# A change to a kernel

A Trainium2 kernel in Tile for eight cores. Each change is traced through the code before it is run; then its result is given, and at the end why.

## The inputs

From the reference program:

~~~python
D_MODEL = 1024
BATCH = 1
SEQ = 1024
DEPTH = 2
A_HEADS = 8
A_HEAD_DIM = 64
A_WIDTH = A_HEADS * A_HEAD_DIM
IDX_HEADS = 8
IDX_DIM = 64
TOPK_MAX = 256
Q_BLOCK = 128
REL_BUCKETS = 32
REL_MAX_DIST = 128
B_HEADS = 4
B_KEY_DIM = 64
B_VAL_DIM = 128
B_KEY_WIDTH = B_HEADS * B_KEY_DIM
B_VAL_WIDTH = B_HEADS * B_VAL_DIM
GATE_RANK = 16
GATE_NORMALIZER = 16.0
GLA_CHUNK = 64
LRU_WIDTH = D_MODEL
LRU_BLOCKS = 4
LRU_BLOCK_DIM = LRU_WIDTH // LRU_BLOCKS
CONV_WIDTH = 4
LRU_C = 8.0
EPS = 1e-6
N_EVEN = (DEPTH + 1) // 2
N_ODD = DEPTH // 2
EVEN_SPLIT_SIZES = (
    A_WIDTH, A_WIDTH, A_WIDTH, A_WIDTH,
    IDX_HEADS * IDX_DIM, IDX_DIM, IDX_HEADS,
    B_KEY_WIDTH, B_KEY_WIDTH, B_VAL_WIDTH,
    B_VAL_WIDTH, GATE_RANK,
)
EVEN_IN = sum(EVEN_SPLIT_SIZES)
MIX_WIDTH_EVEN = A_WIDTH + B_VAL_WIDTH
kernel_name = "hybrid_dsa_gla_rglru_sandwich"
_drawn_inputs = setup_float32
def setup_float32(seed: int = 0) -> dict:
    key = jax.random.key(0)
    ks = jax.random.split(key, 20)
    f32 = jnp.float32
    def nrm(k, shape, scale):
        return jax.random.normal(k, shape, f32) * scale
    u = jax.random.uniform(ks[16], (N_ODD, LRU_WIDTH), f32, 0.9, 0.999)
    a0 = u ** (1.0 / LRU_C)
    return {
        'x': nrm(ks[0], (BATCH, SEQ, D_MODEL), 1.0),
        'rel_bias': nrm(ks[1], (REL_BUCKETS, A_HEADS), 0.2),
        'pre_norm': 1.0 + nrm(ks[2], (DEPTH, D_MODEL), 0.05),
        'post_norm': 1.0 + nrm(ks[3], (DEPTH, D_MODEL), 0.05),
        'even_w_in': nrm(ks[4], (N_EVEN, D_MODEL, EVEN_IN), D_MODEL ** -0.5),
        'even_gate_w2': nrm(ks[5], (N_EVEN, GATE_RANK, B_KEY_WIDTH), GATE_RANK ** -0.5),
        'even_gate_b2': nrm(ks[6], (N_EVEN, B_KEY_WIDTH), 0.1),
        'even_w_out': nrm(ks[7], (N_EVEN, MIX_WIDTH_EVEN, D_MODEL), MIX_WIDTH_EVEN ** -0.5),
        'odd_w_in': nrm(ks[8], (N_ODD, D_MODEL, 2 * LRU_WIDTH), D_MODEL ** -0.5),
        'odd_conv_w': nrm(ks[9], (N_ODD, CONV_WIDTH, LRU_WIDTH), CONV_WIDTH ** -0.5),
        'odd_conv_b': nrm(ks[10], (N_ODD, LRU_WIDTH), 0.02),
        'odd_w_a': nrm(ks[11], (N_ODD, LRU_BLOCKS, LRU_BLOCK_DIM, LRU_BLOCK_DIM), LRU_BLOCK_DIM ** -0.5),
        'odd_b_a': nrm(ks[12], (N_ODD, LRU_WIDTH), 0.02),
        'odd_w_x': nrm(ks[13], (N_ODD, LRU_BLOCKS, LRU_BLOCK_DIM, LRU_BLOCK_DIM), LRU_BLOCK_DIM ** -0.5),
        'odd_b_x': nrm(ks[14], (N_ODD, LRU_WIDTH), 0.02),
        'odd_lambda': jnp.log(a0) - jnp.log1p(-a0),
        'odd_w_out': nrm(ks[15], (N_ODD, LRU_WIDTH, D_MODEL), LRU_WIDTH ** -0.5),
    }
def setup_float32(seed=0):
    import zlib
    import numpy as np
    out = dict(_drawn_inputs(seed))
    spreads = {}
    factors = {'rel_bias': 3.087, 'odd_b_a': 22.387, 'odd_b_x': 8.0}
    for name, (base, spread) in spreads.items():
        noise = np.random.default_rng([zlib.crc32(name.encode()), seed]).standard_normal(out[name].shape)
        drawn = base * np.exp(spread * noise) if base else spread * noise
        out[name] = __import__('jax').numpy.asarray(drawn.astype(out[name].dtype))
    for name, factor in factors.items():
        out[name] = (out[name] * factor).astype(out[name].dtype)
    return out
def setup_inputs():
    return {k: jnp.asarray(v).astype(jnp.bfloat16) for k, v in setup_float32(0).items()}
~~~

## The kernel

This version passes the check below. Parts that the changes do not touch are left out, as marked.

~~~python
import contextlib
import math
import numpy as np
import ml_dtypes
import concourse.bass as bass
from concourse import mybir
dt = mybir.dt
A = mybir.AluOpType
F = mybir.ActivationFunctionType
X = mybir.AxisListType.X
BF, FP = dt.bfloat16, dt.float32
GROUPS = [list(range(8))]
# ... lines 13 to 23 left out
def _consts():
# ... lines 25 to 28 left out
    ident = np.eye(128, dtype=np.float32).astype(bf)
# ... lines 30 to 45 left out
    pm = (np.arange(8)[None, :] < np.arange(8)[:, None]).astype(np.float32)
    return cmask, ident, u, oneh.astype(bf), pm
def kernel(tc, ins, outs):
# ... lines 49 to 58 left out
    pid_pool = nc.gpsimd.partition_id()
    pid_dve = nc.vector.partition_id()
# ... lines 61 to 64 left out
    with es:
# ... lines 66 to 71 left out
        def T(shape, dtype, name, **k):
            return P.tile(shape, dtype, name=name, **k)
        def L(shape, dtype, name, **k):
            return stage[0].tile(shape, dtype, name=name, **k)
        es0 = contextlib.ExitStack()
        stage[0] = es0.enter_context(tc.sbuf_pool(name="layer0", bufs=1))
        def big(name):
            return PS.tile([128, 1024], FP, name=name, tag="big", bufs=2)
        def sm(name, shape=(128, 512), dtype=FP):
            return PS.tile(list(shape), dtype, name=name, tag="sm", bufs=4)
        def after(load, inst):
            tc.add_manual_dep(load.ins, inst.ins.name,
                              mybir.DependencyInfo(mybir.DependencyClass.Sync, mybir.DependencyReason.DATA), reason="load order")
        def behind(inst, first):
            tc.add_manual_dep(inst.ins, first.ins.name,
                              mybir.DependencyInfo(mybir.DependencyClass.NoSync, mybir.DependencyReason.DATA), reason="issue order")
        def load(dst, src):
            return nc.sync.dma_start(out=dst, in_=src)
        def wsl(lo, hi):
            return w_in[0, :, lo:hi].rearrange("(k p) f -> p k f", p=128)
        x = T([128, 1024], BF, "x")
        load(x[:], x_d[0, :, :])
        ident = T([128, 128], BF, "ident")
        load(ident[:], ident_d[:, :])
        prm = T([56, 128], BF, "prm")
        load(prm[0:16, :], ins["pre_norm"][:, :].rearrange("l (k p) -> (l k) p", p=128))
        w_ik = L([128, 8, 72], BF, "w_ik")
        load(w_ik[:], wsl(2560, 2632))
        w_lr = L([128, 8, 16], BF, "w_lr")
        load(w_lr[:], wsl(4168, 4184))
        w2 = L([17, 256], BF, "w2")
        load(w2[0:16, :], ins["even_gate_w2"][0, :, :])
        load(w2[16:17, :], ins["even_gate_b2"][0:1, :])
        load(prm[16:24, :], ins["odd_lambda"][0, :].rearrange("(k p) -> k p", p=128))
        load(prm[24:56, :], ins["odd_conv_w"][0].rearrange("j (k p) -> (j k) p", p=128))
        WQ = T([128, 8, 1024], BF, "WQ", tag="WQ")
        load(WQ[:, :, 512:1024], wsl(2048, 2560))
        usb = L([128, 258], FP, "usb")
        load(usb[:], u_d[:, :])
        pm = T([128, 8], FP, "pm")
        load(pm[:], pm_d[bass.ds(pid_sp, 1), :].partition_broadcast(128))
        relb = L([32, 8], BF, "relb")
        load(relb[:], ins["rel_bias"][:, :])
        oneh = L([32, 384], BF, "oneh")
        load(oneh[:], oneh_d[:, :])
        flip = L([128, 128], BF, "flip")
        load(flip[:], flip_d[:, :])
        cmask = L([128, 1024], BF, "cmask", tag="cm")
        load(cmask[:], cmask_d[:, bass.ds(1024 - pid_sp * 128, 1024)])
        ones1 = T([1, 128], BF, "ones1")
        nc.gpsimd.memset(ones1[:], 1.0)
        mhalf = T([128, 1], FP, "mhalf")
        nc.gpsimd.memset(mhalf[:], -0.5)
        junk = T([128, 1024], BF, "junk")
        onec = T([128, 1], FP, "onec")
        nc.gpsimd.memset(onec[:], 1.0)
        wt = T([128, 512], BF, "wt")
        nc.vector.memset(wt[:], 0.0)
        def warm(n, size=128):
# ... lines 131 to 136 stand in the diff
            r = T([128, ss.shape[1]], FP, name + "r")
            nc.gpsimd.tensor_scalar(out=v[:], in0=ss[:], scalar1=1.0 / n, scalar2=1e-6, op0=A.mult, op1=A.add)
            last_pow[0] = nc.gpsimd.tensor_tensor(out=r[:], in0=v[:], in1=mhalf[:].to_broadcast(list(ss.shape)), op=A.pow)
            return r
        def rstd2(src, name, scale=1.0):
            sa = T([128, 2], FP, name + "s")
            nc.scalar.activation(junk[:, 0:512], src[:, 0:512], F.Square, scale=scale / 32.0, accum_out=sa[:, 0:1])
            nc.vector.tensor_tensor_reduce(out=junk[:, 512:1024], in0=src[:, 512:1024], in1=src[:, 512:1024], scale=scale * scale / 1024.0, scalar=0.0,
                                           op0=A.mult, op1=A.add, accum_out=sa[:, 1:2])
            v = T([128, 1], FP, name + "v")
            rr = T([128, 1], FP, name + "r")
            nc.gpsimd.tensor_scalar(out=v[:], in0=sa[:, 0:1], scalar1=sa[:, 1:2], scalar2=1e-6, op0=A.add, op1=A.add)
            last_pow[0] = nc.gpsimd.tensor_tensor(out=rr[:], in0=v[:], in1=mhalf[:], op=A.pow)
            return rr
        def transposed(src, wcol, name):
            dst = T([128, 8, 128], BF, name, tag=name)
            for hf in range(2):
                pt = sm("pt" + name, (128, 4, 128), BF)
                for q in range(4):
                    k = hf * 4 + q
                    nc.tensor.transpose(pt[:, q, :], src[:, k * 128:(k + 1) * 128], ident[:])
                if hf == 0:
                    nc.vector.tensor_tensor(out=dst[:, 0:4, :], in0=pt[:], in1=wcol[:, 0:4].unsqueeze(2).to_broadcast([128, 4, 128]), op=A.mult)
                else:
                    for q in range(4):
                        nc.scalar.activation(dst[:, 4 + q, :], pt[:, q, :], F.Copy, scale=wcol[:, 4 + q:5 + q])
            return dst
        streams = iter(range(100))
        def allgather(dst, src):
            with tc.high_priority(), tc.collective(replica_groups=GROUPS, shared_outs=[dst], sems=1, stream=next(streams)) as cc:
                (r,) = cc.sems
                inc = cc.remote_dma_broadcast_einops(dst, src, remote_sem=r, repeat="R p f -> S p R f")
                cc.wait_inc(r, inc, acquire=[dst])
        r0 = rstd2(x, "r0")
        pow0 = last_pow[0]
        warm(5, 512)
        pprm = sm("pprm", (128, 16), BF)
        nc.tensor.transpose(pprm[:], prm[0:16, :], ident[0:16, 0:16])
        npre = T([128, 2, 8], FP, "npre")
        nc.vector.tensor_copy(npre[:].rearrange("p a b -> p (a b)"), pprm[:])
        xT = transposed(x, npre[:, 0, :], "xT")
        warm(4)
        pik = sm("pik")
        for k in range(8):
            nc.tensor.matmul(pik[:, 0:72], lhsT=xT[:, k, :], rhs=w_ik[:, k, :], start=(k == 0), stop=(k == 7))
        plr = sm("plr", (128, 16))
        for k in range(8):
            nc.tensor.matmul(plr[:], lhsT=xT[:, k, :], rhs=w_lr[:, k, :], start=(k == 0), stop=(k == 7))
        lr = T([128, 17], BF, "lr")
        nc.gpsimd.memset(lr[:, 16:17], 1.0)
        nc.scalar.activation(lr[:, 0:16], plr[:], F.Copy, scale=r0[:])
# ... lines 188 to 219 left out
        xnT = transposed(xn0, npre[:, 0, :], "hT")
# ... lines 221 to 235 left out
        nc.scalar.copy(Gsb[:], pG[:])
        cd = T([128, 32, 128], BF, "cd")
        for j in range(4):
            for g in range(2):
                i0 = j * 8 + g * 4
                cdi = nc.gpsimd.tensor_tensor(out=cd[:, i0:i0 + 4, :], in0=ident[:].unsqueeze(1).to_broadcast([128, 4, 128]),
                                        in1=prmT[:, 24 + i0:28 + i0].unsqueeze(2).to_broadcast([128, 4, 128]), op=A.mult)
        WK = T([128, 8, 1024], BF, "WK", tag="WK")
        ld_k = load(WK[:, :, 0:512], wsl(512, 1024))
        after(ld_k, dg0)
        load(WQ[:, :, 0:512], wsl(0, 512))
        Gd = DR.tile([8, 384], BF, name="Gd")
        load(Gd[:], Gsb[:])
        load(WK[:, :, 512:1024], wsl(1024, 1536))
        Tr = L([128, 8, 256], BF, "Tr")
        gap = Gd[:]
        load(Tr[:], bass.AP(tensor=gap.tensor, offset=gap.offset, ap=[[1, 128], [384, 8], [1, 256]]))
        warm(10)
        psc = big("psc")
        rls = {}
        def acc(h, hf):
            nc.tensor.matmul(psc[:, hf * 512:(hf + 1) * 512], lhsT=dg[:, h, :], rhs=rls[hf, h][:],
                             start=(h == 0), stop=(h == 7))
        amax2 = T([128, 2], FP, "amax2")
        def accs(u):
            hf, h2 = u
            acc(2 * h2, hf)
            acc(2 * h2 + 1, hf)
            if h2 == 3:
                nc.vector.tensor_reduce(out=amax2[:, hf:hf + 1], in_=psc[:, hf * 512:(hf + 1) * 512], axis=X, op=A.max, apply_absolute_value=True)
        units = [(hf, h2) for hf in range(2) for h2 in range(4)]
        for n, (hf, h2) in enumerate(units):
            for par in range(2):
                h = 2 * h2 + par
                pil = sm("pil")
                nc.tensor.matmul(pil[:], lhsT=iqT[:, par, h2, :], rhs=ikT[:, hf * 4:hf * 4 + 4, :], start=True, stop=True)
                rl = W2.tile([128, 512], BF, name="rl", tag="rl", bufs=4)
                rls[hf, h] = rl
                if par == 0:
                    nc.scalar.activation(rl[:], pil[:], F.Relu)
# ... lines 276 to 278 left out
                accs(units[n - 1])
        accs(units[-1])
        rn = T([128, 1], FP, "rn")
        nc.vector.tensor_scalar(out=rn[:], in0=amax2[:, 0:1], scalar1=amax2[:, 1:2], scalar2=1e-12, op0=A.max, op1=A.max)
        nc.vector.reciprocal(rn[:], rn[:])
        nc.vector.tensor_scalar(out=rn[:], in0=rn[:], scalar1=0.49, scalar2=None, op0=A.mult)
        s32 = L([128, 1024], FP, "s32")
        sbf = L([128, 1024], BF, "sbf")
# ... lines 287 to 295 stand in the diff
        junk2 = L([128, 1024], BF, "junk2", tag="ikT")
        for i in range(N_BISECT):
            dl = 2.0 ** -(i + 2)
            tlo = T([128, 1], FP, f"tlo{i}")
            thi = T([128, 1], FP, f"thi{i}")
            tl_ = nc.gpsimd.tensor_scalar(out=tlo[:], in0=thr[:], scalar1=-dl, scalar2=None, op0=A.add)
            if i == 0:
                behind(tl_, pow0)
            nc.gpsimd.tensor_scalar(out=thi[:], in0=thr[:], scalar1=dl, scalar2=None, op0=A.add)
            nc.vector.tensor_scalar(out=junk2[:], in0=sbf[:], scalar1=thr[:], scalar2=0.5 - TOPK, op0=A.is_ge, op1=A.add, accum_out=gcnt[:])
# ... lines 306 to 311 left out
        nc.vector.tensor_scalar(out=hi[:], in0=thr[:], scalar1=hw, scalar2=None, op0=A.add)
        nc.gpsimd.tensor_scalar(out=lo[:], in0=thr[:], scalar1=-hw, scalar2=None, op0=A.add)
        nc.vector.tensor_scalar(out=junk2[:], in0=sbf[:], scalar1=hi[:], scalar2=0.0, op0=A.is_ge, op1=A.add, accum_out=cnt[:])
        cand = L([128, 1024], FP, "cand")
        nc.vector.scalar_tensor_tensor(out=cand[:], in0=junk2[:], scalar=NEG, in1=s32[:], op0=A.mult, op1=A.add)
# ... lines 317 to 319 left out
        nc.gpsimd.tensor_scalar(out=kk[:], in0=cnt[:], scalar1=-1.0, scalar2=TOPK, op0=A.mult, op1=A.add)
# ... lines 321 to 323 left out
        nc.gpsimd.tensor_scalar(out=eqk[:], in0=iot[:], scalar1=kk[:], scalar2=None, op0=A.is_equal)
        m8 = T([128, 8], FP, "m8")
        nc.vector.max(m8[:], cand[:])
        t32 = T([128, 1], FP, "t32")
        nc.vector.tensor_tensor(out=m8[:], in0=m8[:], in1=eqk[:], op=A.mult)
        nc.vector.tensor_reduce(out=t32[:], in_=m8[:], axis=X, op=A.add)
        nc.vector.tensor_scalar(out=t32[:], in0=t32[:], scalar1=g8[:], scalar2=lo[:], op0=A.add, op1=A.max)
        sel = L([128, 1024], BF, "sel", tag="cm")
        for hf in range(2):
            sl = slice(hf * 512, (hf + 1) * 512)
            nc.vector.tensor_scalar(out=sel[:, sl], in0=s32[:, sl], scalar1=t32[:], scalar2=None, op0=A.is_ge)
        k_own = L([128, 512], BF, "k_own")
        v_own = L([128, 520], BF, "v_own")
        v1v = v_own[:].rearrange("p (h e) -> p h e", e=65)
        behind(nc.gpsimd.memset(v1v[:, :, 64:65], 1.0), pow0)
        pk = sm("pk", (128, 4, 128))
        for c in range(4):
# ... lines 341 to 346 stand in the diff
        nc.tensor.matmul(pGc[:, 0, :], lhsT=usb[:, 0:128], rhs=sp[:], start=True, stop=True)
        nc.tensor.matmul(pGc[:, 1, :], lhsT=usb[:, 128:256], rhs=sp[:], start=True, stop=True)
        eq = L([128, 256], FP, "eq")
        ek = L([128, 256], FP, "ek")
        et = L([128, 256], FP, "et")
        nc.scalar.activation(et[:], pGc[:, 1, :], F.Exp)
        nc.scalar.activation(eq[:], pGc[:, 0, :], F.Exp)
        nc.scalar.activation(ek[:], pGc[:, 0, :], F.Exp, scale=-1.0)
        pgt = sm("pgt", (128, 2, 2))
        for p2 in range(2):
            nc.tensor.matmul(pgt[:, p2, :], lhsT=sp[:, p2 * 128:(p2 + 1) * 128], rhs=usb[:, 256:258], start=True, stop=True)
        U_own = L([128, 130], FP, "U_own")
        nc.scalar.copy(U_own[:, 128:130], pgt[:, :, 0])
        gmid = T([128, 2], FP, "gmid")
        nc.scalar.copy(gmid[:], pgt[:, :, 1])
        pq = sm("pq", (128, 4, 128))
        def q_chunk(c):
            for k in range(8):
                nc.tensor.matmul(pq[:, c, :], lhsT=WQ[:, k, c * 128:(c + 1) * 128], rhs=xnT[:, k, :], start=(k == 0), stop=(k == 7))
# ... lines 366 to 370 left out
        ev_qT = nc.scalar.copy(qT[:], pq[:])
        Tb = L([128, 2, 8, 128], BF, "Tb")
        def band_block(g):
            pT_ = sm("pT_", (128, 2, 2, 128))
            nc.tensor.matmul(pT_[:], lhsT=flip[:], rhs=Tr[:, 2 * g:2 * g + 2, :], start=True, stop=True)
            for dlt in range(2):
                nc.scalar.activation(Tb[:, 1 - dlt, g::4, :], pT_[:, :, dlt, :], F.Exp)
        for g in range(4):
            band_block(g)
        pv = sm("pv", (128, 8, 64))
        for k in range(8):
            nc.tensor.matmul(pv[:], lhsT=xnT[:, k, :], rhs=WK[:, k, 512:1024], start=(k == 0), stop=(k == 7))
        nc.scalar.copy(v1v[:, :, 0:64], pv[:])
        VG = L([128, 8, 520], BF, "VG")
        allgather(VG[:], v_own[:])
        w_b = L([128, 8, 1024], BF, "w_b", tag="WB")
        load(w_b[:, :, 0:512], wsl(2632, 3144))
        ld_bv = load(w_b[:, :, 512:1024], wsl(3144, 3656))
        after(ld_bv, ev_qT)
        E = L([128, 9, 8, 128], BF, "E")
        behind(nc.gpsimd.memset(E[:, 0], 0.0), pow0)
        def e_block(j):
            pl = big("pl")
            for h2 in range(4):
                for par in range(2):
                    b0 = par * 64
                    nc.tensor.matmul(pl[:, par * 512 + h2 * 128:par * 512 + (h2 + 1) * 128], lhsT=KG[b0:b0 + 64, j, h2 * 128:(h2 + 1) * 128],
# ... lines 398 to 406 stand in the diff
            nc.tensor.matmul(pqk[:], lhsT=xnT[:, k, :], rhs=w_b[:, k, 0:512], start=(k == 0), stop=(k == 7))
        qk = L([128, 512], FP, "qk", tag="qk")
        nc.scalar.copy(qk[:], pqk[:])
        kt = L([128, 256], BF, "kt")
        nc.gpsimd.tensor_tensor(out=kt[:], in0=qk[:, 256:512], in1=et[:], op=A.mult)
        e_block(2)
        e_block(3)
        pbv = sm("pbv")
        for k in range(8):
            nc.tensor.matmul(pbv[:], lhsT=xnT[:, k, :], rhs=w_b[:, k, 512:1024], start=(k == 0), stop=(k == 7))
        bv = L([128, 512], BF, "bv")
        nc.scalar.copy(bv[:], pbv[:])
        qd = L([128, 256], BF, "qd")
        kd = L([128, 256], BF, "kd")
        nc.gpsimd.tensor_tensor(out=qd[:], in0=qk[:, 0:256], in1=eq[:], op=A.mult)
        nc.gpsimd.tensor_tensor(out=kd[:], in0=qk[:, 256:512], in1=ek[:], op=A.mult)
        e_block(4)
        e_block(5)
        pU = sm("pU", (128, 2, 128))
        for h in range(4):
            r0_ = (h % 2) * 64
            nc.tensor.matmul(pU[r0_:r0_ + 64, h // 2, :], lhsT=kt[:, h * 64:(h + 1) * 64], rhs=bv[:, h * 128:(h + 1) * 128],
                             start=True, stop=True)
        nc.scalar.copy(U_own[:, 0:128].bitcast(BF), pU[:].rearrange("p a b -> p (a b)"))
        UG = L([128, 8, 130], FP, "UG")
# ... lines 432 to 442 stand in the diff
        load(w_o[:, 0:4], wo_src[:, 0:4])
        np0 = T([128, 1024], BF, "npost0")
        load(np0[:], ins["post_norm"][0:1, :].partition_broadcast(128))
        w_xr = T([128, 8, 1024], BF, "w_xr", tag="WQ")
# ... lines 447 to 452 stand in the diff
            nc.tensor.transpose(pqd[:, 2 + c, :], kd[:, c * 128:(c + 1) * 128], ident[:])
        qkT = L([128, 4, 128], BF, "qkT")
        nc.scalar.copy(qkT[:], pqd[:])
        AT0 = L([128, 4, 128], BF, "AT0")
        for par in range(2):
            pA = sm("pA", (128, 2, 128))
            b0 = par * 64
            for g in range(2):
                nc.tensor.matmul(pA[:, g, :], lhsT=qkT[b0:b0 + 64, 2 + g, :], rhs=qkT[b0:b0 + 64, g, :], start=True, stop=True)
# ... lines 462 to 483 stand in the diff
        for p2 in range(2):
            nc.vector.tensor_tensor_scan(out=cum[:, p2, :], data0=onec[:].to_broadcast([128, 8]), data1=gm[:, p2, :], initial=0.0, op0=A.mult, op1=A.add)
        tot = T([128, 2], FP, "tot")
# ... lines 487 to 557 stand in the diff
        for i, n in enumerate(["odd_conv_b", "odd_b_a", "odd_b_x"]):
            load(brow[0:1, i, :], ins[n][0:1, :])
        w_ax = L([128, 2, 8, 256], BF, "w_ax")
        load(w_ax[:, 0], ins["odd_w_a"][0].rearrange("n (k p) e -> p (n k) e", p=128))
        load(w_ax[:, 1], ins["odd_w_x"][0].rearrange("n (k p) e -> p (n k) e", p=128))
        w_oo = L([128, 8, 1024], BF, "w_oo")
# ... lines 564 to 606 stand in the diff
            for q in range(4):
                i = hf * 4 + q
                for j in range(4):
                    nc.tensor.matmul(pc[:, q, :], lhsT=cd[:, j * 8 + i, :], rhs=XR[:, i, j:j + 128], start=(j == 0), stop=False)
                nc.tensor.matmul(pc[:, q, :], lhsT=brow[0:1, 0, i * 128:(i + 1) * 128], rhs=ones1[:], start=False, stop=True)
# ... lines 612 to 623 stand in the diff
                for q in range(4):
                    i = hf * 4 + q
                    n, eh = i // 2, i % 2
                    for kk_ in range(2):
# ... lines 628 to 633 stand in the diff
            la = L([128, 4, 128], FP, "la", tag="la", bufs=2)
            nc.vector.scalar_tensor_tensor(out=la[:], in0=tr[:], scalar=1.0, in1=lam4[:, sl].unsqueeze(2).to_broadcast([128, 4, 128]), op0=A.add, op1=A.mult)
# ... lines 636 to 691 stand in the diff
            nc.sync.dma_start(out=out[0, j * 128:(j + 1) * 128, :], in_=FA[:, j, :])
~~~

## The check

Each version is built for the chip and then run in the instruction-level simulator with its race detector on. The run must end, and the outputs must be finite and agree with the reference within bounds. A version can fail by a data race, a semaphore race, a deadlock, NaN or inf, wrong values, a read of memory that it has not written, or a refusal by the build. The simulator fills memory that was never written with NaN and refuses most reads of bytes that still belong to an earlier tile. Tile gives a tile its slot at its first write; tiles of one tag take their slots in the order in which the code first writes them, while other ready work may be reordered; a deadlock over slots is found when the kernel is built. The race detector takes semaphore waits and drains, with what follows from them, as order. Queue order serves between TensorE's matmuls and transposes, except in the row-tile case below; on another engine it does not order a compute instruction's write after an earlier compute instruction's read, whatever the distance. It also counts as data races, when nothing orders them, two engines on one PSUM bank and 32-partition quadrant, reads included; two matmuls from different row tiles of one tiling mode into one bank and quadrant; and two Pool instructions in which different Q7 cores both read or both write the same 16 partitions, the cores being counted from each operand's start partition. A wait on an engine's compute instruction covers its earlier compute instructions. Most reads of SBUF or PSUM bytes last written under another tensor's name are refused, padding included.

## Change 1, to the kernel above

~~~diff
--- before.py
+++ after.py
@@ -131,6 +131,16 @@
             pw = sm("pw")
             for _ in range(n):
                 nc.tensor.matmul(pw[:, 0:size], lhsT=wt[:, 0:128], rhs=wt[:, 0:size], start=True, stop=True)
+        ident32 = T([128, 128], FP, "ident32")
+        nc.gpsimd.tensor_copy(ident32[:], ident[:])
+        ones32 = T([128, 128], FP, "ones32")
+        nc.gpsimd.memset(ones32[:], 1.0)
+        pmA = T([128, 8], FP, "pmA")
+        pmC = T([128, 8], FP, "pmC")
+        nc.gpsimd.tensor_copy(pmA[:], pm[:])
+        nc.gpsimd.memset(pmA[:, 0:1], 0.0)
+        nc.gpsimd.tensor_scalar(out=pmC[:], in0=pm[:], scalar1=-1.0, scalar2=1.0, op0=A.mult, op1=A.add)
+        nc.gpsimd.memset(pmC[:, 0:1], 0.0)
         last_pow = [None]
         def rstd_of(ss, n, name):
             v = T([128, ss.shape[1]], FP, name + "v")
@@ -287,9 +297,7 @@
         for hf in range(2):
             sl = slice(hf * 512, (hf + 1) * 512)
             nc.tensor.matmul(psc[:, sl], lhsT=ident[:], rhs=cmask[:, sl], start=False, stop=True, skip_group_check=True)
-        nc.scalar.activation(sbf[:, 0:512], psc[:, 0:512], F.Copy, scale=rn[:])
-        nc.vector.tensor_scalar(out=sbf[:, 512:1024], in0=psc[:, 512:1024], scalar1=rn[:], scalar2=None, op0=A.mult)
-        nc.scalar.activation(s32[:], psc[:], F.Copy, scale=rn[:])
+        nc.scalar.activation(sbf[:], psc[:], F.Copy, scale=rn[:])
         thr = T([128, 1], FP, "thr0")
         nc.vector.memset(thr[:], 0.0)
         gcnt = T([128, 1], FP, "gcnt")
@@ -341,6 +349,7 @@
             for k in range(8):
                 nc.tensor.matmul(pk[:, c, :], lhsT=WK[:, k, c * 128:(c + 1) * 128], rhs=xnT[:, k, :], start=(k == 0), stop=(k == 7))
         ev_k = nc.scalar.copy(k_own[:], pk[:].rearrange("p a b -> p (a b)"))
+        nc.scalar.activation(s32[:], psc[:], F.Copy, scale=rn[:])
         KG = L([128, 8, 512], BF, "KG")
         allgather(KG[:], k_own[:])
         pGc = sm("pGc", (128, 2, 256))
@@ -398,9 +407,9 @@
                                      rhs=qT[b0:b0 + 64, h2, :], start=True, stop=True)
             return nc.scalar.activation(E[:, 1 + j].rearrange("p a b -> p (a b)"), pl[:], F.Exp, scale=0.125)
         ev_e0 = e_block(0)
-        w_bg = L([128, 8, 512], BF, "w_bg")
-        ld_bg = load(w_bg[:], wsl(3656, 4168))
-        after(ld_bg, ev_e0)
+        w_ag = L([128, 8, 512], BF, "w_ag")
+        ld_ag = load(w_ag[:], wsl(1536, 2048))
+        after(ld_ag, ev_e0)
         e_block(1)
         pqk = sm("pqk")
         for k in range(8):
@@ -432,11 +441,13 @@
         allgather(UG[:], U_own[:])
         ev_e6 = e_block(6)
         e_block(7)
-        band = E[:, bass.ds(pid_pool, 2)]
-        nc.gpsimd.tensor_tensor(out=band, in0=band, in1=Tb[:], op=A.mult)
-        w_ag = L([128, 8, 512], BF, "w_ag")
-        ld_ag = load(w_ag[:], wsl(1536, 2048))
-        after(ld_ag, ev_e6)
+        band = E[:, bass.ds(pid_pool, 2), 4:8, :]
+        nc.gpsimd.tensor_tensor(out=band, in0=band, in1=Tb[:, :, 4:8, :], op=A.mult)
+        band = E[:, bass.ds(pid_dve, 2), 0:4, :]
+        nc.vector.tensor_tensor(out=band, in0=band, in1=Tb[:, :, 0:4, :], op=A.mult)
+        w_bg = L([128, 8, 512], BF, "w_bg")
+        ld_bg = load(w_bg[:], wsl(3656, 4168))
+        after(ld_bg, ev_e6)
         w_o = L([128, 8, 1024], BF, "w_o", tag="WB")
         wo_src = ins["even_w_out"][0].rearrange("(k p) f -> p k f", p=128)
         load(w_o[:, 4:8], wo_src[:, 4:8])
@@ -447,6 +458,19 @@
         load(w_xr[:], ins["odd_w_in"][0, :, 0:1024].rearrange("(k p) f -> p k f", p=128))
         w_g = T([128, 8, 1024], BF, "w_g", tag="WK")
         load(w_g[:], ins["odd_w_in"][0, :, 1024:2048].rearrange("(k p) f -> p k f", p=128))
+        def gate(wt, lo_, name):
+            pg = sm("pg" + name)
+            for k in range(8):
+                nc.tensor.matmul(pg[:], lhsT=xnT[:, k, :], rhs=wt[:, k, lo_:lo_ + 512], start=(k == 0), stop=(k == 7))
+            th = L([128, 512], BF, "th" + name)
+            nc.scalar.activation(th[:], pg[:], F.Tanh, scale=0.5)
+            z = L([128, 512], FP, "z" + name)
+            nc.scalar.activation(z[:], pg[:], F.Copy, scale=0.5)
+            s = L([128, 512], FP, "sg" + name)
+            nc.gpsimd.tensor_tensor(out=s[:], in0=th[:], in1=z[:], op=A.mult)
+            nc.gpsimd.tensor_tensor(out=s[:], in0=s[:], in1=z[:], op=A.add)
+            return s
+        sag = gate(w_ag, 0, "a")
         pqd = sm("pqd", (128, 4, 128), BF)
         for c in range(2):
             nc.tensor.transpose(pqd[:, c, :], qd[:, c * 128:(c + 1) * 128], ident[:])
@@ -462,22 +486,7 @@
             nc.scalar.copy(AT0[:, par::2, :], pA[:])
         AT = L([128, 4, 128], BF, "AT")
         nc.gpsimd.affine_select(out=AT[:], in_=AT0[:], compare_op=A.is_ge, fill=0.0, base=0, pattern=[[0, 4], [1, 128]], channel_multiplier=-1)
-        def gate(wt, lo_, name):
-            pg = sm("pg" + name)
-            for k in range(8):
-                nc.tensor.matmul(pg[:], lhsT=xnT[:, k, :], rhs=wt[:, k, lo_:lo_ + 512], start=(k == 0), stop=(k == 7))
-            th = L([128, 512], BF, "th" + name)
-            nc.scalar.activation(th[:], pg[:], F.Tanh, scale=0.5)
-            z = L([128, 512], FP, "z" + name)
-            nc.scalar.activation(z[:], pg[:], F.Copy, scale=0.5)
-            s = L([128, 512], FP, "sg" + name)
-            nc.gpsimd.tensor_tensor(out=s[:], in0=th[:], in1=z[:], op=A.mult)
-            nc.gpsimd.tensor_tensor(out=s[:], in0=s[:], in1=z[:], op=A.add)
-            return s
-        sbg = gate(w_bg, 0, "b")
-        sag = gate(w_ag, 0, "a")
         mixin = L([128, 1024], BF, "mixin")
-        pselT = sm("pselT", (128, 8, 128), BF)
         gm = T([128, 2, 8], FP, "gm")
         nc.vector.tensor_tensor(out=gm[:], in0=UG[:, :, 128:130].rearrange("p j a -> p a j"), in1=pm[:].unsqueeze(1).to_broadcast([128, 2, 8]), op=A.mult)
         cum = T([128, 2, 8], FP, "cum")
@@ -487,71 +496,81 @@
         nc.vector.tensor_tensor(out=tot[:], in0=cum[:, :, 7], in1=gmid[:], op=A.add)
         selT = L([128, 8, 128], BF, "selT", tag="dg")
         for hf in range(2):
-            for c in range(hf * 4, hf * 4 + 4):
-                nc.tensor.transpose(pselT[:, c, :], sel[:, c * 128:(c + 1) * 128], ident[:])
-        nc.scalar.copy(selT[:, 0:4], pselT[:, 0:4])
-        nc.vector.tensor_copy(selT[:, 4:8], pselT[:, 4:8])
-        wS = T([128, 2, 8], FP, "wS")
+            pselT = sm("pselT", (128, 4, 128), BF)
+            for c in range(4):
+                nc.tensor.transpose(pselT[:, c, :], sel[:, (hf * 4 + c) * 128:(hf * 4 + c + 1) * 128], ident[:])
+            if hf == 0:
+                nc.scalar.copy(selT[:, 0:4], pselT[:])
+            else:
+                nc.vector.tensor_copy(selT[:, 4:8], pselT[:])
+        wE = T([128, 2, 8], FP, "wE")
         for p2 in range(2):
-            nc.scalar.activation(wS[:, p2, :], cum[:, p2, :], F.Exp, scale=-1.0, bias=tot[:, p2:p2 + 1])
+            nc.scalar.activation(wE[:, p2, :], cum[:, p2, :], F.Exp, scale=-1.0, bias=tot[:, p2:p2 + 1])
+        wS = T([128, 7, 2], BF, "wS")
+        nc.vector.tensor_tensor(out=wS[:].rearrange("p j a -> p a j"), in0=wE[:, :, 0:7], in1=pm[:, 0:7].unsqueeze(1).to_broadcast([128, 2, 7]), op=A.mult)
+        US = L([128, 7, 2, 128], BF, "US")
+        nc.vector.tensor_tensor(out=US[:], in0=UG[:, 0:7, 0:128].bitcast(BF).rearrange("p j (a v) -> p j a v", a=2),
+                                in1=wS[:].unsqueeze(3).to_broadcast([128, 7, 2, 128]), op=A.mult)
         pavs = [sm("pav0", (128, 4, 65)), sm("pav1", (128, 4, 65))]
-        for h in range(8):
-            hp = (h % 2) * 4 + h // 2
-            if h == 2:
-                nc.vector.tensor_tensor(out=wS[:], in0=wS[:], in1=pm[:].unsqueeze(1).to_broadcast([128, 2, 8]), op=A.mult)
-                WD = L([128, 7, 2, 128], BF, "WD")
-                for j in range(7):
-                    for p2 in range(2):
-                        nc.scalar.activation(WD[:, j, p2, :], ident[:], F.Copy, scale=wS[:, p2, j:j + 1])
+        rsum = T([128, 8], FP, "rsum")
+        def gated(h):
+            nc.vector.scalar_tensor_tensor(out=mixin[:, h * 64:(h + 1) * 64], in0=pavs[h % 2][:, h // 2, 0:64], scalar=rsum[:, h:h + 1],
+                                           in1=sag[:, h * 64:(h + 1) * 64], op0=A.mult, op1=A.mult)
+        def attend(h):
+            par, h2 = h % 2, h // 2
             Pt = W2.tile([128, 8, 128], BF, name="Pt", tag="Pt", bufs=3)
-            eng = nc.gpsimd if h == 7 else nc.vector
-            eng.tensor_tensor(out=Pt[:], in0=E[:, 1:9, hp, :], in1=selT[:], op=A.mult)
+            nc.vector.tensor_tensor(out=Pt[:], in0=E[:, 1:9, par * 4 + h2, :], in1=selT[:], op=A.mult)
             for c in range(8):
-                nc.tensor.matmul(pavs[h // 4][:, h % 4, :], lhsT=Pt[:, c, :], rhs=VG[:, c, h * 65:(h + 1) * 65],
+                nc.tensor.matmul(pavs[par][:, h2, :], lhsT=Pt[:, c, :], rhs=VG[:, c, h * 65:(h + 1) * 65],
                                  start=(c == 0), stop=(c == 7))
-        rsum = T([128, 8], FP, "rsum")
-        av = L([128, 8, 64], FP, "av", tag="qk")
-        for g in range(2):
-            hs = slice(g * 4, g * 4 + 4)
-            nc.vector.reciprocal(rsum[:, hs], pavs[g][:, :, 64])
-            nc.vector.tensor_tensor(out=av[:, hs], in0=pavs[g][:, :, 0:64], in1=rsum[:, hs].unsqueeze(2).to_broadcast([128, 4, 64]), op=A.mult)
-            nc.vector.tensor_tensor(out=mixin[:, g * 256:(g + 1) * 256], in0=av[:, hs].rearrange("p a b -> p (a b)"),
-                                    in1=sag[:, g * 256:(g + 1) * 256], op=A.mult)
+        for h in (0, 2, 4, 6, 1):
+            attend(h)
+        sbg = gate(w_bg, 0, "b")
+        nc.vector.reciprocal(rsum[:, 0::2], pavs[0][:, :, 64])
+        for h in (3, 5):
+            attend(h)
+        for h in (0, 2, 4, 6):
+            gated(h)
+        attend(7)
         pS = sm("pS", (128, 2, 128))
-        for p2 in range(2):
-            for j in range(7):
-                nc.tensor.matmul(pS[:, p2, :], lhsT=WD[:, j, p2, :], rhs=UG[:, j, p2 * 64:(p2 + 1) * 64].bitcast(BF), start=(j == 0), stop=(j == 6))
+        for j in range(7):
+            nc.tensor.matmul(pS[:], lhsT=ident[:], rhs=US[:, j], start=(j == 0), stop=(j == 6))
         Sb = L([128, 4, 128], BF, "Sb")
         behind(nc.gpsimd.memset(Sb[:], 0.0), pow0)
         nc.scalar.copy(Sb[0:64, 0::2, :], pS[0:64])
         nc.scalar.copy(Sb[64:128, 1::2, :], pS[64:128])
+        nc.vector.reciprocal(rsum[:, 1::2], pavs[1][:, :, 64])
+        for h in (1, 3, 5, 7):
+            gated(h)
         po = sm("po", (128, 4, 128))
         for h in range(4):
             nc.tensor.matmul(po[:, h, :], lhsT=AT[:, h, :], rhs=bv[:, h * 128:(h + 1) * 128], start=True, stop=False)
             nc.tensor.matmul(po[:, h, :], lhsT=qkT[:, h // 2, :], rhs=Sb[:, h, :], start=False, stop=True)
+        mT = T([128, 8, 128], BF, "mT", tag="xT")
         ssh = T([128, 4], FP, "ssh")
         for h in range(4):
             nc.scalar.activation(junk[:, 0:128], po[:, h, :], F.Square, scale=0.125, accum_out=ssh[:, h:h + 1])
         rh = rstd_of(ssh, 128.0, "rh")
+        pta = sm("pta", (128, 4, 128), BF)
+        for q in range(4):
+            nc.tensor.transpose(pta[:, q, :], mixin[:, q * 128:(q + 1) * 128], ident[:])
+        nc.scalar.copy(mT[:, 0:4, :], pta[:])
         rh8 = T([128, 4], FP, "rh8")
         nc.vector.tensor_scalar(out=rh8[:], in0=rh[:], scalar1=0.125, scalar2=None, op0=A.mult)
         for h in range(4):
             hs = slice(512 + h * 128, 512 + (h + 1) * 128)
             nc.vector.scalar_tensor_tensor(out=mixin[:, hs], in0=po[:, h, :], scalar=rh8[:, h:h + 1], in1=sbg[:, h * 128:(h + 1) * 128], op0=A.mult, op1=A.mult)
-        mT = T([128, 8, 128], BF, "mT", tag="xT")
         ptg = sm("ptg", (128, 4, 128), BF)
         for q in range(4):
             nc.tensor.transpose(ptg[:, q, :], mixin[:, (4 + q) * 128:(5 + q) * 128], ident[:])
         nc.scalar.copy(mT[:, 4:8, :], ptg[:])
-        pta = sm("pta", (128, 4, 128), BF)
-        for q in range(4):
-            nc.tensor.transpose(pta[:, q, :], mixin[:, q * 128:(q + 1) * 128], ident[:])
-        nc.scalar.copy(mT[:, 0:4, :], pta[:])
-        pmix = big("pmix")
-        for i, k in enumerate([4, 5, 6, 7, 0, 1, 2, 3]):
+        pm01 = [sm("pmix0"), sm("pmix1")]
+        warm(4)
+        for order, last in (((0, 1, 2, 3), False), ((4, 5, 6, 7), True)):
             for hf in range(2):
-                nc.tensor.matmul(pmix[:, hf * 512:(hf + 1) * 512], lhsT=mT[:, k, :], rhs=w_o[:, k, hf * 512:(hf + 1) * 512],
-                                 start=(i == 0), stop=(i == 7))
+                for k in order:
+                    nc.tensor.matmul(pm01[hf][:], lhsT=mT[:, k, :], rhs=w_o[:, k, hf * 512:(hf + 1) * 512],
+                                     start=(k == 0), stop=(k == 7))
         es0.close()
         stage[0] = es.enter_context(tc.sbuf_pool(name="layer1", bufs=1, reuse_waits="tile"))
         brow = L([1, 3, 1024], BF, "brow")
@@ -564,43 +583,78 @@
         load(w_oo[:], ins["odd_w_out"][0].rearrange("(k p) f -> p k f", p=128))
         np1 = L([128, 1024], BF, "npost1")
         load(np1[:], ins["post_norm"][1:2, :].partition_broadcast(128))
-        def sumsq(src, name, scale=1.0):
-            s2 = T([128, 1], FP, "ss" + name)
-            nc.scalar.activation(junk[:], src, F.Square, scale=scale, accum_out=s2[:])
-            return s2
-        rp0 = rstd_of(sumsq(pmix[:], "p0"), 1024.0, "rp0")
-        x1 = L([128, 1024], FP, "x1")
-        tmp0 = L([128, 1024], FP, "tmp0", tag="hr")
-        nc.vector.scalar_tensor_tensor(out=tmp0[:], in0=pmix[:], scalar=rp0[:], in1=np0[:], op0=A.mult, op1=A.mult)
-        nc.vector.tensor_tensor(out=x1[:], in0=tmp0[:], in1=x[:], op=A.add)
-        r1 = rstd_of(sumsq(x1[:], "1"), 1024.0, "r1")
-        xn = T([128, 1024], BF, "xn1", tag="xn")
-        nc.vector.tensor_scalar(out=xn[:], in0=x1[:], scalar1=r1[:], scalar2=None, op0=A.mult)
-        hT = transposed(xn, npre[:, 1, :], "hT1")
+        H2 = [slice(0, 512), slice(512, 1024)]
+        def sumsq2(srcs, name, scale=1.0):
+            sa = T([128, 2], FP, name + "s")
+            for i, one in enumerate(srcs):
+                nc.scalar.activation(junk[:, H2[i]], one, F.Square, scale=scale / 32.0, accum_out=sa[:, i:i + 1])
+            v = T([128, 1], FP, name + "v")
+            rr = T([128, 1], FP, name + "r")
+            nc.gpsimd.tensor_scalar(out=v[:], in0=sa[:, 0:1], scalar1=sa[:, 1:2], scalar2=1e-6, op0=A.add, op1=A.add)
+            nc.gpsimd.tensor_tensor(out=rr[:], in0=v[:], in1=mhalf[:], op=A.pow)
+            return rr
+        rp0 = sumsq2([pm01[0][:], pm01[1][:]], "rp0")
+        pn = L([128, 1024], FP, "pn", tag="pn")
+        x1b = T([128, 1024], BF, "x1b", tag="xn")
+        for hf in range(2):
+            nc.vector.tensor_tensor(out=pn[:, H2[hf]], in0=pm01[hf][:], in1=np0[:, H2[hf]], op=A.mult)
+        for hf in range(2):
+            nc.vector.scalar_tensor_tensor(out=x1b[:, H2[hf]], in0=pn[:, H2[hf]], scalar=rp0[:], in1=x[:, H2[hf]], op0=A.mult, op1=A.add)
+        r1 = sumsq2([x1b[:, H2[0]], x1b[:, H2[1]]], "r1")
+        hT = T([128, 8, 128], BF, "hT1", tag="hT1")
+        for hf in range(2):
+            pt = sm("pthT1", (128, 4, 128), BF)
+            for q in range(4):
+                k = hf * 4 + q
+                nc.tensor.transpose(pt[:, q, :], x1b[:, k * 128:(k + 1) * 128], ident[:])
+            nc.vector.tensor_tensor(out=hT[:, hf * 4:hf * 4 + 4, :], in0=pt[:],
+                                    in1=npre[:, 1, hf * 4:hf * 4 + 4].unsqueeze(2).to_broadcast([128, 4, 128]), op=A.mult)
+        R1 = T([128, 128], FP, "R1")
+        dr1 = T([128, 128], FP, "dr1")
         XR = L([128, 8, 131], BF, "XR")
-        tails = T([128, 8, 3], BF, "tails")
-        for hf in range(2):
+        pxs = []
+        def px_half(hf):
             px = sm("px", (128, 4, 128))
+            pxs.append(px)
             for q in range(4):
                 i = hf * 4 + q
                 for k in range(8):
                     nc.tensor.matmul(px[:, q, :], lhsT=w_xr[:, k, i * 128:(i + 1) * 128], rhs=hT[:, k, :], start=(k == 0), stop=(k == 7))
-            nc.vector.tensor_copy(tails[:, hf * 4:hf * 4 + 4, :], px[:, :, 125:128])
-            nc.scalar.copy(XR[:, hf * 4:hf * 4 + 4, 3:131], px[:])
+        px_half(0)
+        nc.vector.tensor_scalar(out=dr1[:], in0=ident32[:], scalar1=r1[:], scalar2=None, op0=A.mult)
+        pR = sm("pR", (128, 128))
+        nc.tensor.matmul(pR[:], lhsT=ones32[:], rhs=dr1[:], start=True, stop=True)
+        nc.scalar.copy(R1[:], pR[:])
+        px_half(1)
+        R4 = R1[:].unsqueeze(1).to_broadcast([128, 4, 128])
+        for hf in range(2):
+            nc.vector.tensor_tensor(out=XR[:, hf * 4:hf * 4 + 4, 3:131], in0=pxs[hf][:], in1=R4, op=A.mult)
+        tails = T([128, 8, 3], BF, "tails")
+        nc.vector.tensor_copy(tails[:], XR[:, :, 128:131])
         HB = T([128, 9, 24], BF, "HB")
         nc.gpsimd.memset(HB[:, 0, :], 0.0)
         allgather(HB[:, 1:9, :], tails[:].rearrange("p a b -> p (a b)"))
+        hn = T([128, 8, 128], BF, "hn", tag="xT")
+        for hf in range(2):
+            nc.vector.tensor_tensor(out=hn[:, hf * 4:hf * 4 + 4], in0=hT[:, hf * 4:hf * 4 + 4], in1=R4, op=A.mult)
         nc.vector.tensor_copy(XR[:, :, 0:3], HB[:, bass.ds(pid_dve, 1), :].rearrange("p o (a b) -> p (o a) b", b=3))
         sgT = L([128, 8, 128], FP, "sgT")
-        for hf in range(2):
+        def g_half(hf):
             pgx = sm("pgx", (128, 4, 128))
             for q in range(4):
                 i = hf * 4 + q
                 for k in range(8):
-                    nc.tensor.matmul(pgx[:, q, :], lhsT=w_g[:, k, i * 128:(i + 1) * 128], rhs=hT[:, k, :], start=(k == 0), stop=(k == 7))
+                    nc.tensor.matmul(pgx[:, q, :], lhsT=w_g[:, k, i * 128:(i + 1) * 128], rhs=hn[:, k, :], start=(k == 0), stop=(k == 7))
+            return pgx
+        def g_act(hf, pgx):
             thg = L([128, 4, 128], FP, "thg", tag="thg", bufs=2)
             nc.scalar.activation(thg[:], pgx[:], F.Tanh, scale=0.5)
+            return thg
+        def g_mul(hf, pgx, thg):
             nc.vector.scalar_tensor_tensor(out=sgT[:, hf * 4:hf * 4 + 4, :], in0=thg[:], scalar=1.0, in1=pgx[:], op0=A.add, op1=A.mult)
+        pgx0 = g_half(0)
+        thg0 = g_act(0, pgx0)
+        g_mul(0, pgx0, thg0)
         XC = L([128, 8, 128], BF, "XC")
         for hf in range(2):
             pc = sm("pc", (128, 4, 128))
@@ -612,12 +666,11 @@
             nc.scalar.copy(XC[:, hf * 4:hf * 4 + 4, :], pc[:])
         AA = L([128, 8, 128], FP, "AA")
         UU = L([128, 8, 128], FP, "UU")
-        CS = T([128, 8, 2], FP, "CS")
+        LS = T([128, 8], FP, "LS")
+        CS = T([128, 2, 8], FP, "CS")
         hraw = L([128, 8, 128], FP, "hraw", tag="hr")
-        ea = T([128, 8], FP, "ea")
-        halves = []
-        for hf in range(2):
-            sl = slice(hf * 4, hf * 4 + 4)
+        gates = []
+        for hf in range(2):
             pr = sm("pr", (128, 4, 128))
             pi = sm("pi", (128, 4, 128))
             for wi, pp in ((0, pr), (1, pi)):
@@ -628,6 +681,11 @@
                         nc.tensor.matmul(pp[:, q, :], lhsT=w_ax[:, wi, 2 * n + kk_, eh * 128:(eh + 1) * 128], rhs=XC[:, 2 * n + kk_, :],
                                          start=(kk_ == 0), stop=False)
                     nc.tensor.matmul(pp[:, q, :], lhsT=brow[0:1, 1 + wi, i * 128:(i + 1) * 128], rhs=ones1[:], start=False, stop=True)
+            gates.append((pr, pi))
+        ws, tls = [], []
+        for hf in range(2):
+            sl = slice(hf * 4, hf * 4 + 4)
+            pr, pi = gates[hf]
             tr = L([128, 4, 128], FP, "tr", tag="tr", bufs=2)
             ti = L([128, 4, 128], FP, "ti", tag="ti", bufs=2)
             nc.scalar.activation(tr[:], pr[:], F.Tanh, scale=0.5)
@@ -636,56 +694,53 @@
             nc.scalar.activation(ti[:], pi[:], F.Tanh, scale=0.5)
             nc.scalar.activation(AA[:, sl, :], la[:], F.Exp)
             tl = L([128, 4, 128], FP, "tl", tag="tl", bufs=2)
-            nc.scalar.activation(tl[:], la[:], F.Tanh, scale=-1.0)
-            a2 = L([128, 4, 128], FP, "a2", tag="a2", bufs=2)
-            nc.scalar.activation(a2[:], AA[:, sl, :], F.Square)
-            nc.vector.tensor_reduce(out=CS[:, sl, 0], in_=la[:], axis=X, op=A.add)
-            nc.scalar.activation(ea[:, sl], CS[:, sl, 0], F.Exp)
+            nc.scalar.activation(tl[:], la[:], F.Tanh, scale=-0.5)
             nc.vector.scalar_tensor_tensor(out=ti[:], in0=ti[:], scalar=1.0, in1=XC[:, sl, :], op0=A.add, op1=A.mult)
-            nc.vector.scalar_tensor_tensor(out=tl[:], in0=a2[:], scalar=1.0, in1=tl[:], op0=A.add, op1=A.mult)
-            halves.append((ti, tl))
-        for hf, (ti, tl) in enumerate(halves):
+            nc.vector.scalar_tensor_tensor(out=ti[:], in0=AA[:, sl, :], scalar=1.0, in1=ti[:], op0=A.add, op1=A.mult)
+            nc.vector.tensor_reduce(out=LS[:, sl], in_=la[:], axis=X, op=A.add)
+            ws.append(ti)
+            tls.append(tl)
+        nc.scalar.activation(CS[:, 0, :], LS[:], F.Exp)
+        for hf in range(2):
             sl = slice(hf * 4, hf * 4 + 4)
             mu = L([128, 4, 128], FP, "mu", tag="mu", bufs=2)
-            sq = nc.scalar.activation(mu[:], tl[:], F.Sqrt, scale=0.25)
-            nc.vector.tensor_tensor(out=UU[:, sl, :], in0=ti[:], in1=mu[:], op=A.mult)
-            nc.vector.tensor_tensor_scan(out=hraw[:, sl, :].rearrange("p a b -> p (a b)"), data0=AA[:, sl, :].rearrange("p a b -> p (a b)"),
-                                         data1=UU[:, sl, :].rearrange("p a b -> p (a b)"), initial=0.0, op0=A.mult, op1=A.add)
-            s0 = hf * 4
-            lk = T([128, 3], FP, f"lk{hf}")
-            nc.vector.tensor_tensor(out=lk[:], in0=ea[:, s0 + 1:s0 + 4], in1=hraw[:, s0:s0 + 3, 127], op=A.mult)
-            nc.vector.tensor_tensor(out=CS[:, s0 + 1:s0 + 4, 1], in0=hraw[:, s0 + 1:s0 + 4, 127], in1=lk[:], op=A.subtract)
-            nc.vector.tensor_copy(CS[:, s0:s0 + 1, 1], hraw[:, s0:s0 + 1, 127])
-        CG = L([128, 8, 16], FP, "CG")
+            nc.scalar.activation(mu[:], tls[hf][:], F.Sqrt, scale=0.25)
+            nc.vector.tensor_tensor(out=UU[:, sl, :], in0=ws[hf][:], in1=mu[:], op=A.mult)
+            for i in range(hf * 4, hf * 4 + 4):
+                nc.vector.tensor_tensor_scan(out=hraw[:, i, :], data0=AA[:, i, :], data1=UU[:, i, :], initial=0.0, op0=A.mult, op1=A.add)
+        nc.vector.tensor_copy(CS[:, 1, :], hraw[:, :, 127])
+        CG = T([128, 8, 16], FP, "CG")
         allgather(CG[:], CS[:].rearrange("p a b -> p (a b)"))
-        cgv = CG[:].rearrange("p j (i b) -> p i j b", b=2)
+        pgx1 = g_half(1)
+        thg1 = g_act(1, pgx1)
+        g_mul(1, pgx1, thg1)
+        x1 = L([128, 1024], FP, "x1")
+        nc.vector.scalar_tensor_tensor(out=x1[:], in0=pn[:], scalar=rp0[:], in1=x[:], op0=A.mult, op1=A.add)
+        cgv = CG[:].rearrange("p j (b i) -> p b i j", b=2)
         ca = T([128, 8, 8], FP, "ca")
         ch = T([128, 8, 8], FP, "ch")
-        pmb = pm[:].unsqueeze(1).to_broadcast([128, 8, 8])
-        nc.vector.tensor_tensor(out=ca[:], in0=cgv[:, :, :, 0], in1=pmb, op=A.mult)
-        nc.vector.tensor_tensor(out=ch[:], in0=cgv[:, :, :, 1], in1=pmb, op=A.mult)
-        nc.scalar.activation(ca[:], ca[:], F.Exp)
-        nc.vector.memset(ca[:, :, 0], 0.0)
+        nc.vector.tensor_tensor(out=ca[:], in0=cgv[:, 0], in1=pmA[:].unsqueeze(1).to_broadcast([128, 8, 8]), op=A.mult)
+        nc.vector.tensor_tensor(out=ch[:], in0=cgv[:, 1], in1=pm[:].unsqueeze(1).to_broadcast([128, 8, 8]), op=A.mult)
+        nc.vector.tensor_tensor(out=ca[:], in0=ca[:], in1=pmC[:].unsqueeze(1).to_broadcast([128, 8, 8]), op=A.add)
         hc = T([128, 8, 8], FP, "hc")
         nc.vector.tensor_tensor_scan(out=hc[:].rearrange("p a b -> p (a b)"), data0=ca[:].rearrange("p a b -> p (a b)"),
                                      data1=ch[:].rearrange("p a b -> p (a b)"), initial=0.0, op0=A.mult, op1=A.add)
         hh = L([128, 8, 128], FP, "hh", tag="hr")
         yT = L([128, 8, 128], BF, "yT")
-        pf = big("pf")
+        warm(16, 512)
+        pf = [sm("pf0"), sm("pf1")]
         for i in range(8):
             nc.vector.tensor_tensor_scan(out=hh[:, i, :], data0=AA[:, i, :], data1=UU[:, i, :], initial=hc[:, i, 7:8], op0=A.mult, op1=A.add)
-            eng = nc.gpsimd if i % 2 else nc.vector
+            eng = nc.vector if i in (3, 7) else nc.gpsimd
             eng.tensor_tensor(out=yT[:, i, :], in0=hh[:, i, :], in1=sgT[:, i, :], op=A.mult)
             for hf in range(2):
-                nc.tensor.matmul(pf[:, hf * 512:(hf + 1) * 512], lhsT=yT[:, i, :], rhs=w_oo[:, i, hf * 512:(hf + 1) * 512],
-                                 start=(i == 0), stop=(i == 7))
-        rf = rstd_of(sumsq(pf[:], "f", 0.5), 1024.0, "rpf")
-        rf2 = T([128, 1], FP, "rf2")
-        nc.vector.tensor_scalar(out=rf2[:], in0=rf[:], scalar1=0.5, scalar2=None, op0=A.mult)
-        tmpf = L([128, 1024], FP, "tmpf", tag="hr")
+                nc.tensor.matmul(pf[hf][:], lhsT=yT[:, i, :], rhs=w_oo[:, i, hf * 512:(hf + 1) * 512], start=(i == 0), stop=(i == 7))
+        rf = sumsq2([pf[0][:], pf[1][:]], "rpf", 0.5)
+        pn1 = L([128, 1024], FP, "pn1", tag="pn")
+        for hf in range(2):
+            nc.vector.scalar_tensor_tensor(out=pn1[:, H2[hf]], in0=pf[hf][:], scalar=0.5, in1=np1[:, H2[hf]], op0=A.mult, op1=A.mult)
         fin = L([128, 1024], BF, "fin")
-        nc.vector.scalar_tensor_tensor(out=tmpf[:], in0=pf[:], scalar=rf2[:], in1=np1[:], op0=A.mult, op1=A.mult)
-        nc.vector.tensor_tensor(out=fin[:], in0=tmpf[:], in1=x1[:], op=A.add)
+        nc.vector.scalar_tensor_tensor(out=fin[:], in0=pn1[:], scalar=rf[:], in1=x1[:], op0=A.mult, op1=A.add)
         FA = L([128, 8, 1024], BF, "FA")
         allgather(FA[:], fin[:])
         for j in range(8):
~~~

### Trace

1. Hunks in order.
 - 131: new Pool tiles `ident32`, `ones32`, `pmA`, `pmC`.
 - 287: `sbf` becomes one ScalarE evacuation of `psc`; the `s32` evacuation is removed here.
 - 341: `nc.scalar.activation(s32[:], psc[:], ...)` is added after `ev_k`.
 - 398 and 432: `w_bg` and `w_ag` swap load places; the band multiply on `E` splits into heads 4:8 on Pool and 0:4 on VectorE.
 - 447 and 462: `gate` moves up, `sag` early; `sbg` moves into the attention block.
 - 487: `pselT` becomes two tiles, `wE`/`wS`/`US` replace `WD`, `attend`/`gated` replace the head loop, `pmix` becomes two "sm" tiles.
 - 564: `sumsq2`, `pn`, `x1b`, `R1`, `dr1`, `hn`; r1 is applied after the projection for `px`, and before it, in `hn`, for the `w_g` one.
 - 612 to 636: gates and carries rewritten (`LS`, `CS`, `ca`, `ch`), `pf` becomes two "sm" tiles.

2. Hunk 131. `nc.gpsimd.tensor_copy(ident32[:], ident[:])` reads `ident`, loaded earlier; `pmA`/`pmC` read `pm`, loaded by `load(pm[:], pm_d[...])` above. All are SBUF operands, so Pool may use them; the Trainium skill's GPSIMD page forbids only PSUM. Pool starts each at partition 0, so every core stays on its own 16 partitions. Closed.

3. Hunk 287, `sbf`. One ACTIVATE reads `psc` [128,1024] across two banks and writes bf16 to SBUF. The `cmask` matmuls into `psc` come before it in the code, so it depends on both. Each half of `sbf` was scaled by the same `rn`, so the values agree. Closed.

4. Hunk 287 with 341, `s32`. Who writes `s32` before its first reader? Before the change, the code order was: `s32 = L([128, 1024], FP, "s32")`, then `nc.scalar.activation(s32[:], psc[:], F.Copy, scale=rn[:])`, then the bisect loop, then the readers. After it, the only printed write stands after `ev_k = nc.scalar.copy(k_own[:], ...)`.
 The readers did not move. The first is `nc.vector.scalar_tensor_tensor(out=cand[:], in0=junk2[:], scalar=NEG, in1=s32[:], ...)`, printed right after `cand = L(...)`. Two more are in the loop `nc.vector.tensor_scalar(out=sel[:, sl], in0=s32[:, sl], scalar1=t32[:], ...)` for hf=0 and hf=1. All three precede `k_own = L(...)`, which itself precedes `pk`, `ev_k` and the new write.

5. Could Tile move the write ahead of the reads? Dependences come from access history in code order. At the `cand` line the history of `s32` holds no write, so no read-after-write edge is made. When the ACTIVATE is traced it follows three reads, so it gets a write-after-read edge and is held behind them. Reordering of ready work cannot put it first.
 Could an earlier write exist in an omitted line? Lines 306 to 311 are the remainder of the bisect body and its set-up of `hi`/`lo`; nothing printed shows a write of `s32` there, and the former full evacuation left no need for one. The tile has its own name as tag in a bufs=1 pool, so no other tile supplies its bytes under that name. The read of `s32` at `cand` is of a tile never written and not yet given a slot. This is a fault on every schedule.

6. `psc` itself: the tag "big" has two slots and `psc` now lives until after `ev_k`; `pl` comes later at `e_block`, so its slots free in order. No cycle through `big`.

7. Band split. Pool writes `E[:, pid..+2, 4:8, :]`, VectorE writes heads 0:4; `Tb[:, 1 - dlt, g::4, :]` places all eight heads before either. The element ranges are disjoint. Each engine uses its own `pid`. Closed.

8. Gates. `sag` reads `w_ag`, now loaded behind `ev_e0`; `sbg` reads `w_bg`, loaded behind `ev_e6`. Each tile is written by its load before its gate. Closed.

9. Attention block. `pavs` hold two of four "sm" slots; `pselT`, `pgb`, `pS`, `po` rotate through the rest. Odd heads go to `pavs[1]`, even to `pavs[0]`, with column `h2`, and `gated` reads `pavs[h % 2][:, h // 2, 0:64]`, matching. A head's `start=True` clears bits in that bank only after the previous head in it ended, so finished sums stay. `rsum[:, 0::2]` takes heads 0,2,4,6, right for `pavs[0]`. Closed.

10. `US`: `wS` [128,7,2] is exp(tot-cum) times `pm`; the identity matmul sums seven [128,256] slices into `pS`, the same sum as the diagonal `WD` form. Closed.

11. Layer 1. `pR[m,n]` is the sum over k of `dr1[k,n]`, hence r1 for token n on every partition; `R4` multiplies token columns of `px` and `hT`. `pxs[0]`, `pR`, `pxs[1]` take three "sm" slots. `hn` on tag "xT" follows `mT`, whose readers are the mix matmuls. Closed.

12. Recurrence. With a = exp(la), 1-a² = (1+a)²·tanh(-la/2); the code multiplies by (1+a) and takes sqrt of 0.25·tanh(-la/2), the same as before. `pr, pi` for both halves fill all four "sm" slots, and `pgx0` and `pc` were evacuated in code before. For core 0, `pm` is zero: `ca` is 1 except column 0, `ch` is 0, so hc=0. For core 3, columns 1 and 2 take the gathered decays, column 0 is 0 and columns 3 to 7 are 1, so column 7 holds the carry. Closed.

13. Weighing. Steps 7 to 12 show consistent rewrites. Step 5 is certain: `cand` reads `s32` before any instruction writes it, and the moved evacuation is ordered after those reads. The wrong threshold and selection that would follow are secondary. Because the tile has no slot at that read, the builder may report it in its own terms, even as a wait that cannot be met, but the nature of the fault is a read of memory never written. The forecast is a failure by an unwritten read.

Verdict before the run: it reads memory that it has not written, or goes out of bounds (chance of passing: 3 in 100).

### Result

The version read memory that it had not written, or went out of bounds.

~~~text
concourse.bass_interp.WorkerFailure: Worker process crashed during simulation: 1 (exit code 1), 2 (exit code 1), 3 (exit code 1), 4 (exit code 1), 5 (exit code 1), 6 (exit code 1), 7 (exit code 1), 8 (exit code 1)
Worker 1 raised RuntimeError: Attempt to read data for sbuf tensor s32_462 (id: 69) accessed memory that's uninitialized
(The other workers' errors are in this exception's `raised`, and on stderr.)
~~~

## Trying a fix

Step 5 found it: Worker 1's "sbuf tensor s32_462 (id: 69)" is the `s32` that `cand` reads before its only printed write, now after `ev_k`. The write must precede the `cand` read in code; placing it just before `cand` keeps it off the `sbf` evacuation and the bisection.

~~~diff
--- before.py
+++ after.py
@@ -321,4 +321,5 @@
         nc.gpsimd.tensor_scalar(out=lo[:], in0=thr[:], scalar1=-hw, scalar2=None, op0=A.add)
         nc.vector.tensor_scalar(out=junk2[:], in0=sbf[:], scalar1=hi[:], scalar2=0.0, op0=A.is_ge, op1=A.add, accum_out=cnt[:])
+        nc.scalar.activation(s32[:], psc[:], F.Copy, scale=rn[:])
         cand = L([128, 1024], FP, "cand")
         nc.vector.scalar_tensor_tensor(out=cand[:], in0=junk2[:], scalar=NEG, in1=s32[:], op0=A.mult, op1=A.add)
@@ -350,5 +351,4 @@
                 nc.tensor.matmul(pk[:, c, :], lhsT=WK[:, k, c * 128:(c + 1) * 128], rhs=xnT[:, k, :], start=(k == 0), stop=(k == 7))
         ev_k = nc.scalar.copy(k_own[:], pk[:].rearrange("p a b -> p (a b)"))
-        nc.scalar.activation(s32[:], psc[:], F.Copy, scale=rn[:])
         KG = L([128, 8, 512], BF, "KG")
         allgather(KG[:], k_own[:])
~~~

The full `s32` evacuation now precedes `cand` and both `sel` reads, so Tile gives those reads a dependence on it. It adds no tile, and `psc` is released before the first `pl` in code order. The main risk is a second fault in the rewritten attention, gate or carry code that the crash hid; the recounted four "sm" slots and values show none. Chance of passing: 87 in 100.

The patched version passed the check.

The run confirms that writing `s32` before `cand` closes the fault, and that the rewritten parts pass with it; no chip ran it. The patch cures the fault. It gives up the place of the evacuation behind `ev_k`, so one part of the change is lost. Directly after the `sbf` evacuation would also precede every printed reader.

## Why change 1 failed

Tile takes dependences from the access history in code order, so a read is ordered only behind writes traced before it. Until the change, the full `s32` evacuation stood right after those of `sbf`, ahead of the bisect loop and of all three reads.

A chip would be harmed (not run): nothing fills `s32` before `cand` and `sel` use it, so the top-k selection would come from leftover SBUF bytes.

The trace in hindsight. The forecast was right. Step 4 decided it by listing the write and the three reads of `s32` in code order, and step 5 showed that no reordering could put the write first. The result settles step 5's doubt about an earlier write in the left-out lines: none had filled the bytes that were read. It also settles step 13's doubt about the form of the report: the build went through, and the simulator refused the read.

Steps 7 to 12 closed the rest of the rewrite, and the patched version, which keeps it, passed. Step 12's identity holds: the earlier code used (1+a²)·tanh(-la), which also equals 1-a², so the two forms agree in value.

To carry over. When a diff moves a tile's only write later in a Tile kernel, list every reader of that tile, unchanged lines included, and check that each still stands after the write in code order.
